# A change to a kernel

A Trainium2 kernel in raw Bass. Each change is traced through the code before it is run; then its result is given, and at the end why.

## The inputs

From the reference program:

~~~python
D_MODEL = 1024
BATCH = 1
SEQ = 512
DEPTH = 2
N_MIXERS = 2
SSM_GROUP = 16
SSM_GROUPS = D_MODEL // SSM_GROUP
SSM_STATE = 64
CONV_WIDTH = 3
FFN_HIDDEN = ((8 * D_MODEL + 3 * 256 - 1) // (3 * 256)) * 256
N_SSM_LAYERS = (DEPTH + 1) // 2
N_CONV_LAYERS = DEPTH // 2
RMS_EPS = 1e-6
DT_MIN = 1e-3
DT_MAX = 1e-1
N_ATTN_LAYERS = (DEPTH + 1) // 2
N_HGRN_LAYERS = DEPTH // 2
ATTN_HEAD_DIM = 64
ATTN_HEADS = D_MODEL // ATTN_HEAD_DIM
DILATED_PATTERNS = ((128, 1), (512, 4), (2048, 16))
N_GROUPS = len(DILATED_PATTERNS)
ROPE_THETA = 10000.0
HGRN_EXPAND = 128
HGRN_HEADS = D_MODEL // HGRN_EXPAND
HGRN_DK = HGRN_EXPAND
HGRN_DV = D_MODEL // HGRN_HEADS
HGRN_CHUNK = 64
D_FF = 4 * D_MODEL
LN_EPS = 1e-5
DEEPNORM_ALPHA = (2 * DEPTH) ** 0.25
DEEPNORM_BETA = (8 * DEPTH) ** -0.25
F32 = jnp.float32
_drawn_inputs = setup_inputs
def setup_inputs(seed=0):
    out = dict(first_inputs(seed))
    for name, value in second_inputs(seed + 1).items():
        if name != "x":
            out[name + "_2"] = value
    return out
def setup_inputs(seed=0):
    import zlib
    import numpy as np
    out = dict(_drawn_inputs(seed))
    spreads = {}
    factors = {'norm1_g': 4.498,
     'norm2_g': 6.319,
     'b_ada': 2.91,
     'ssm_a_re': 64.0,
     'ssm_a_im': 47.384,
     'ssm_log_step': 55.64,
     'ssm_b_re': 64.0,
     'ssm_b_im': 64.0,
     'ssm_c_re': 64.0,
     'ssm_c_im': 64.0,
     'final_g': 2.819,
     'hgrn_norm_g_2': 24.077,
     'lb_logits_2': 8.0}
    for name, (base, spread) in spreads.items():
        noise = np.random.default_rng([zlib.crc32(name.encode()), seed]).standard_normal(out[name].shape)
        drawn = base * np.exp(spread * noise) if base else spread * noise
        out[name] = __import__('jax').numpy.asarray(drawn.astype(out[name].dtype))
    for name, factor in factors.items():
        out[name] = (out[name] * factor).astype(out[name].dtype)
    return out
~~~

## The kernel

This version passes the check below. Parts that the changes do not touch are left out, as marked.

~~~python
import itertools
import math
from contextlib import ExitStack
import numpy as np
from concourse import mybir
from concourse.alu_op_type import AluOpType as ALU
F32 = mybir.dt.float32
F32R = mybir.dt.float32r
BF16 = mybir.dt.bfloat16
I32 = mybir.dt.int32
ACT = mybir.ActivationFunctionType
AX = mybir.AxisListType
P = 128
D = 1024
T = 512
KT = D // P
# ... lines 17 to 20 left out
CL = 8
NC_S5 = T // CL
# ... lines 23 to 25 left out
N_ADA_PE = 8
# ... lines 27 to 61 left out
    before = 0 if n == 1 else 10 + 12 * (n - 2)
# ... lines 63 to 67 left out
    before = 0 if n == 1 else 7 + 9 * (n - 2)
# ... lines 69 to 75 left out
def half_width(p):
    if P_CONV <= p < P_CONVO:
        return (4 * 384, 4 * 384)
    if P_ATTN <= p < P_ATTNO:
        return (4 * 384, 4 * 384)
    if P_HGRN <= p < P_HGRNO:
        return (2048, 2048) if p in (P_HGRN, P_HGRNO - 1) else (1024, 1024)
    if p in (P_FFN_A + 15, P_FFN_A + 16, P_FFN_B + 15, P_FFN_B + 16):
        return (2048, 1024)
    return (2048, 2048)
def build(nc, xT, xU, cT, cC, adap, adaw, bada, norms, s5a, s5bc, s5d, wstream, convw, lnp, hgn, lbl,
          rot, masks, hmask, consts, jsel, gsel, out):
    with ExitStack() as ctx:
        masks = masks.bitcast(BF16)
        def sem(name):
            return ctx.enter_context(nc.semaphore(name))
# ... lines 92 to 96 left out
        MODS = sb("MODS", [P, 96])
        NRM = sb("NRM", [P, 5, KT])
# ... lines 99 to 105 left out
        Rn = sb("Rn", [P, T])
# ... lines 107 to 112 left out
        PS = ctx.enter_context(nc.psum_tensor("PS", [P, 8, 512], F32))
# ... lines 114 to 116 left out
        etmp = sb("etmp", [P, 2, 8, 4, 16], c=s5)
# ... lines 118 to 121 left out
        AB_U = sb("AB_U", [P, 8, 16], c=s5)
        S5A = sb("S5A", [P, 3, 32], c=s5)
        BM = sb("BM", [P, 2, 64], c=s5)
        prmi = sb("prmi", [P, 32], I32, c=s5)
        XU = sb("XU", [P, 64, NC_S5], c=s5)
# ... lines 127 to 129 left out
        bada_s = sb("bada_s", [P, 48], c=s5)
# ... lines 131 to 133 left out
        PH = sb("PH", [P, 7, 32], c=s5)
# ... lines 135 to 137 left out
        ABg = sb("ABg", [P, 8, 16], c=s5)
        JS = sb("JS", [1, 8, P], c=s5)
        prm = sb("prm", [P, 24, 32], c=s5)
        AP_ = sb("AP_", [P, 2, 9, 32], c=s5)
        QP = sb("QP", [P, 2, 8, 32], c=s5)
        AB_f = sb("AB_f", [P, 2, KT], c=s5)
# ... lines 144 to 195 left out
        Hr = (Rn, HS1)
# ... lines 197 to 205 left out
        cv.close()
        consts_in = sem("consts_in")
        s5a_in, bc_in, c_in, cst_in = sem("s5a_in"), sem("bc_in"), sem("c_in"), sem("cst_in")
        land_in = [sem("land_in" + str(i)) for i in range(4)]
        ada_pe, rho_done = sem("ada_pe"), sem("rho_done")
        x_in = sem("x_in")
        xu_in = sem("xu_in")
        late_in = sem("late_in")
        raw_in = [sem("raw_in0"), sem("raw_in1")]
        ada2_in = [sem("ada2_in0"), sem("ada2_in1")]
        ada2_used, c2_in, c2_act = sem("ada2_used"), sem("c2_in"), sem("c2_act")
        split_h = sem("split_h")
        split_l = sem("split_l")
# ... lines 219 to 237 left out
        class Order:
            def __init__(self, eng, s):
                self.eng, self.s, self.n = eng, s, 0
            def step(self, ins):
                ins.then_inc(self.s, 1)
                self.n += 1
            def sync(self):
                self.eng.wait_ge(self.s, self.n)
            def link(self, ins):
                self.step(ins)
                self.sync()
        s5_s = {n: sem("s5_" + n) for n in (
            "fir", "mods", "cact", "ab", "sel", "rn", "ru", "abu", "tab", "e", "f", "tr", "ftc", "kx", "kf", "inc",
            "xin", "inter", "yi", "y", "gh", "gl", "xr", "us", "xu", "u", "f1", "row", "col", "rnp", "bb", "nc", "prm_a", "prm_v")}
# ... lines 252 to 314 left out
            "gl")}
        block = ctx.enter_context(nc.Block())
        def by_class(a):
# ... lines 318 to 323 stand in the diff
            return a.rearrange("p (r n) -> p n r", r=4)[:, 64 * h:64 * h + 64, :]
        def class_columns(a, h):
            return a.rearrange("p (r n) -> p r n", r=4)[:, :, 64 * h:64 * h + 64]
# ... lines 327 to 330 left out
        def _(sp):
            sp.dma_start(S5A[:, :, :], s5a).then_inc(s5a_in, 16)
            sp.dma_start(cs[:, :], cC).then_inc(c_in, 16)
            sp.dma_start(X[:, :, :], xT).then_inc(x_in, 16)
            sp.dma_start(cst[:, 0:3 * P], consts[:, :]).then_inc(cst_in, 16)
            for a in range(2):
                sp.dma_start(raw[:, a, :], adap[a]).then_inc(raw_in[a], 16)
            sp.dma_start(BC[:, :, :, :], s5bc).then_inc(bc_in, 16)
            for i in range(4):
                sp.dma_start(ada_land[i][:, :], adap[2 + i]).then_inc(land_in[i], 16)
            for dst, src in ((BM[:, :, :], hmask[:, 4 * P + T:].rearrange("p (x n) -> p x n", x=2)), (NRM[:, :, :], norms), (bada_s[:, :], bada[:, 0:48]),
                             (S5D[:, :], s5d), (GS[:, :], gsel), (JS[:, :, :], jsel)):
                sp.dma_start(dst, src).then_inc(consts_in, 16)
# ... lines 344 to 350 stand in the diff
                for h in range(2):
                    if isinstance(p, int) and p == 0:
                        sp.wait_ge(ada_pe, N_ADA_PE - 1 + h)
                    else:
                        sp.wait_ge(split_l, 2 * p - 1 + h)
                    sp.dma_start(raw[:, h, 0:widths[h]], wstream[p][:, h * HALF:h * HALF + widths[h]]).then_inc(raw_in[h], 16)
            def load_run(first, end):
                with sp.Fori(0, end - first) as i:
                    load(first + i, half_width(first))
            def load_swiglu(first):
                load_run(first, first + 15)
                load(first + 15, half_width(first + 15))
                load(first + 16, half_width(first + 16))
            load(0, half_width(0))
# ... lines 365 to 371 left out
            sp.wait_ge(hid_l, HID["C"])
            for dst, src in ((ROT[:, :, :], rot[:, :, :]), (MK[:, :, :], masks[:, :, :])):
                sp.dma_start(dst, src).then_inc(late_in, 16)
            load_run(P_ATTN + 2, P_ATTNO)
            load_run(P_ATTNO, P_FFN_C + 2)
            sp.wait_ge(nm_x, tiles_done(5, 7, 1))
            for dst, src in ((HM[:, :, :], hmask[:, 0:4 * P].rearrange("p (r k) -> p r k", r=4)), (RST[:, :], hmask[:, 4 * P:4 * P + T])):
                sp.dma_start(dst, src).then_inc(late_in, 16)
# ... lines 380 to 383 left out
            sp.wait_ge(nm_l, normed_done(8, 7, 0))
            sp.dma_start(out[:, :, half(0)], X[:, :, half(0)]).then_inc(out_done, 16)
            for k in range(0, KT, 2):
                sp.wait_ge(nm_l, normed_done(8, k + 1, 1))
                sp.dma_start(out[:, k:k + 2, half(1)], X[:, k:k + 2, half(1)]).then_inc(out_done, 16)
            sp.wait_ge(out_done, 16 * 5)
        @block.tensor
        def _(pe):
# ... lines 392 to 403 left out
            pe.wait_ge(cst_in, 16)
            for k in range(KT):
                pe.wait_ge(nm_sq, k + 1)
# ... lines 407 to 412 stand in the diff
                else:
                    pe.wait_ge(raw_in[k % 2], 16 if k < 2 else 32)
                    w = raw[:, k % 2, :]
                for a in range(4):
                    last = mm(PS[32 * a:32 * a + 32, 3, :], csb[:, k, :], w[:, a * T:(a + 1) * T], start=k == 0, stop=k == KT - 1, skip_group_check=True)
                last.then_inc(ada_pe, 1)
            pe.wait_ge(s5_s["row"], 1)
# ... lines 420 to 431 stand in the diff
                    pe.wait_ge(s5_s["ftc"], 2 * t + c)
                for i in range(4):
                    last = nc.tensor.transpose(PS[:, 1, i * P:(i + 1) * P], Ft[:, t % 2, c, i, :, :].rearrange("p j h -> p (j h)"), ident)
                last.then_inc(s5_s["tr"], 1)
            def s5_lags(t):
# ... lines 437 to 441 left out
                for c in range(2):
                    for e in range(2):
                        r = slice(64 * e, 64 * e + 64)
# ... lines 445 to 468 left out
            mm(PS[:, 5, P:2 * P], GS[:, 0:P], ABg[:, :, :].rearrange("p g a -> p (g a)"), start=True, stop=True).then_inc(s5_s["sel"], 1)
            pe.wait_ge(s5_s["abu"], 1)
            s5_increments(0)
            for t in range(KT):
# ... lines 473 to 479 left out
                if t:
                    pe.wait_ge(s5_s["yi"], t)
# ... lines 482 to 500 left out
                pe.wait_ge(s5_s["yi"], t + 1)
# ... lines 502 to 930 left out
        def _(act):
            o = Order(act, a_ord)
            A = nc.scalar.activation
            def squares(n, ks, h=None):
                c = slice(0, T) if h is None else half(h)
                for k in ks:
                    if n:
                        act.wait_ge(nm_x, tiles_done(n, k, h))
                    if n == 0 and k >= 2:
                        act.wait_ge(nm_mm, k - 1)
                    if n and k < 2:
                        act.wait_ge(nm_mm, 8 + 2 * (n - 1))
                    if n and k >= 3:
                        act.wait_ge(nm_sa, square_adds_done(n, k - 2, h))
                    A(SQA if n and k == 0 else sq[:, k % 2, c], X[:, k, c], ACT.Square).then_inc(nm_sq, 1)
            def rsqrt_estimate(n, h):
# ... lines 947 to 949 left out
                A(Rn[:, c], nv[:, 1, c], ACT.Exp, scale=-0.5).then_inc(nm_r0, 1)
# ... lines 951 to 968 left out
            def normed(n, h, ks, shift):
                c = half(h)
                for k in ks:
# ... lines 972 to 976 left out
                    if n < 8:
                        A(Hh[:, k, c], t, ACT.Identity, bias=shift(k)).then_inc(nm_h, 1)
                    if n in LN_INDEX:
                        A(X[:, k, c], t, ACT.Identity, bias=shift(k)).then_inc(nm_xb if n < 8 else nm_l, 1)
            def norm(n, shift=None):
# ... lines 982 to 988 left out
                squares(n, (4, 5), 1)
                normed(n, 0, (2, 3), shift)
                squares(n, (6, 7), 1)
# ... lines 992 to 998 left out
                normed(n, 1, range(KT), shift)
                if n in LN_INDEX and n < 8:
# ... lines 1001 to 1014 stand in the diff
            A(yv[:, :], PS[:, 5, :], ACT.Square).then_inc(nm_r0, 1)
            act.wait_ge(bc_in, 16)
            nc.scalar.mul(nC[:, :, :, :], BC[:, 2:4, :, :], -1.0).then_inc(s5_s["nc"], 1)
            act.wait_ge(s5_s["prm_v"], 2)
            nc.scalar.copy(RHO[:, :, 1:], prm[:, 12, :].rearrange("p (i o) -> p i o", o=1).broadcast_to([P, 32, NC_S5 - 1])).then_inc(rho_done, 1)
            act.wait_ge(s5_s["rn"], 1)
            nc.scalar.copy(PS[:, 2, :], Rn[:, :]).then_inc(s5_s["rnp"], 1)
            act.wait_ge(ada_pe, N_ADA_PE)
# ... lines 1023 to 1030 left out
                    act.wait_ge(s5_s["kx"], t - 1)
                nc.scalar.copy(Bb[:, t % 2].rearrange("p c (i h) -> p c i h", i=4), Ft[:, t % 2, :, :, 0, :]).then_inc(s5_s["bb"], 1)
            def s5_u(t):
# ... lines 1034 to 1039 stand in the diff
                last.then_inc(s5_s["u"], 1)
            s5_ft(0)
            s5_uu(0)
            s5_u(0)
            s5_uu(1)
            for t in range(KT):
# ... lines 1046 to 1050 left out
                nc.scalar.copy(Yi[:, :, :, :].rearrange("p j g h -> p g j h"),
                               PS[:, 5, :].rearrange("p (g j h) -> p g j h", g=4, j=8)).then_inc(s5_s["yi"], 1)
# ... lines 1053 to 1062 left out
            for j in range(4):
# ... lines 1064 to 1079 left out
                if j < 3:
                    act.wait_ge(hid_t, 2 * j + 2)
                    act.sem_inc(free_act, 1)
# ... lines 1083 to 1098 left out
            act.sem_inc(free_act, 1)
# ... lines 1100 to 1105 left out
            def act_free(n_hid_t):
                act.wait_ge(hid_t, n_hid_t)
                act.sem_inc(free_act, 1)
# ... lines 1109 to 1123 left out
            def down_pair(p):
                ahead(p)
                act.sem_inc(free_act, 1)
# ... lines 1127 to 1165 left out
            def attn_exp(un, r):
                for h in range(2):
                    act.wait_ge(at_s["max"], 8 * un + 2 * r + h + 1)
                    j = 2 * (r % 2) + h
                    A(Pr[h][:, :], Pr[h][:, :], ACT.Exp, bias=sm[:, 0, j:j + 1], scale=-1.0, accum_out=sm[:, 1, j:j + 1]).then_inc(at_s["p"], 1)
# ... lines 1171 to 1187 left out
            def attn_v0(un):
                for i, lo, hi in ((9, 0, 4), (10, 4, 6)):
                    act.wait_ge(at_s["v0x"], 2 * un + i - 8)
                    nc.scalar.copy(V0[:, lo:hi, :].rearrange("p j e -> p (j e)"), PS[:, attn_bank(un, i), 0:(hi - lo) * P]).then_inc(at_s["v0"], 1)
            for un in range(8):
                p = P_ATTN + 3 * un
                for i in range(9):
                    if i == 0:
                        if un:
                            attn_v12(un - 1, 8)
                            attn_v0(un - 1)
                            act.sem_inc(free_act, 3)
# ... lines 1200 to 1214 left out
            act.sem_inc(free_act, 2)
# ... lines 1216 to 1222 left out
            act.sem_inc(free_act, 1)
            act.sem_inc(free_act, 1)
# ... lines 1225 to 1306 left out
            act.sem_inc(free_act, P_HGRNO - P_HGRN)
            hg_core(3, P_HGRNO + 1, None)
            act.sem_inc(free_act, 1)
# ... lines 1310 to 1314 left out
        def _(dve):
            o = Order(dve, v_ord)
            V_ = nc.vector
            TT, TS, STT = V_.tensor_tensor, V_.tensor_scalar, V_.scalar_tensor_tensor
            link, step, sync = o.link, o.step, o.sync
            def low(p, widths):
                s = p % 2
                for h in range(2):
                    dve.wait_ge(split_h, 2 * p + h + 1)
                    w = w_high(p, h, widths[h]).bitcast(F32)
                    TT(w_low(p, h, widths[h]), raw[:, h, 0:widths[h]], w, ALU.subtract).then_inc(split_l, 1)
            def low_half(p, h):
                dve.wait_ge(split_h, 2 * p + h + 1)
                w = half_width(p)[h]
                TT(w_low(p, h, w), raw[:, h, 0:w], w_high(p, h, w).bitcast(F32), ALU.subtract).then_inc(split_l, 1)
            def ahead(p):
                if p + 1 < N_PAIRS:
                    low(p + 1, half_width(p + 1))
            def newton(r, v, a, b):
                link(TT(a, r, r, ALU.mult))
                link(STT(b, a, -0.5, v, ALU.mult, ALU.mult))
# ... lines 1336 to 1384 stand in the diff
            step(V_.memset(RHO[:, :, 0:1], 0.0))
            step(V_.memset(CS[:, 0, :, 0:1], 1.0))
            step(V_.memset(Xin[:, :, :, 0:1], 0.0))
            link(V_.memset(CS[:, 1, :, 0:1], 0.0))
# ... lines 1389 to 1392 left out
            link(TS(rot_s[:, 1], SH[:, :, :], -2.0, 1.0, ALU.mult, ALU.add))
            ar, ai = AP_[:, 0, :, :], AP_[:, 1, :, :]
            step(V_.memset(ar[:, 0, :], 1.0))
# ... lines 1396 to 1425 stand in the diff
                def both(a):
                    return a.rearrange("p (o i) c -> p o i c", o=1).broadcast_to([P, 2, w, n])
                y = rot_s[:, :, k + 1, lo:hi].rearrange("p x (i o) -> p x i o", o=1).broadcast_to([P, 2, w, n])
                p0 = PS[:, 6:8, :].rearrange("p b n -> p (b n)")[:, 0:2 * w * n].rearrange("p (x i c) -> p x i c", x=2, i=w)
                p1 = ct[:, 0:2 * w * n].rearrange("p (x i c) -> p x i c", x=2, i=w)
                step(TT(p0, both(CS[:, 0, lo:hi, 0:n]), y, ALU.mult))
                link(TT(p1, both(CS[:, 1, lo:hi, 0:n]), y, ALU.mult))
                step(TT(CS[:, 0, lo:hi, n:2 * n], p0[:, 1], p1[:, 0], ALU.subtract))
                link(TT(CS[:, 1, lo:hi, n:2 * n], p0[:, 0], p1[:, 1], ALU.add))
            dve.wait_ge(nm_mm, 8)
            TS(PS[:, 7, :], PS[:, 7, :], RMS_EPS, None, ALU.add).then_inc(nm_v, 1)
# ... lines 1437 to 1439 left out
            link(STT(yv[:, :], yv[:, :], -0.5, PS[:, 7, :], ALU.mult, ALU.mult))
            STT(Rn[:, :], yv[:, :], 1.5, PS[:, 5, :], ALU.add, ALU.mult).then_inc(s5_s["rn"], 1)
            dve.wait_ge(s5_s["rn"], 1)
            def s5_u(t):
                if t >= 2:
                    dve.wait_ge(s5_s["fir"], t - 1)
                STT(u_s[:, t % 2, :], X[:, t, :], AB_f[:, 0, t:t + 1], PS[:, 2, :], ALU.mult, ALU.mult).then_inc(s5_s["xr"], 1)
# ... lines 1447 to 1452 stand in the diff
                dve.wait_ge(s5_s["kx"], t + 1)
                if t:
                    dve.wait_ge(s5_s["fir"], t)
                link(TT(Kf[:, :, :], PS[:, 3, :].rearrange("p (l n) -> p l n", l=8), BM[:, 0:1, :].broadcast_to([P, 8, 64]), ALU.mult))
                STT(Kf[:, 0, :], BM[:, 1, :], S5D[:, t:t + 1], Kf[:, 0, :], ALU.mult, ALU.add).then_inc(s5_s["kf"], 1)
            def s5_f1(t):
# ... lines 1459 to 1466 stand in the diff
                TT(Ft[:, b, 1], p0, p1, ALU.add).then_inc(s5_s["f1"], 1)
                dve.wait_ge(s5_s["f1"], t + 1)
            fl = "p i c -> p (i c)"
            def s5_states(t):
                def twice(a):
                    return a.rearrange("p (o n) -> p o n", o=1).broadcast_to([P, 2, 4 * NC_S5])
# ... lines 1473 to 1476 left out
                step(TT(Q, S, co, ALU.mult))
                step(TT(rt[:, :, :], S, si, ALU.mult))
                sync()
                step(TT(Q[:, 0], Q[:, 0], rt[:, 1], ALU.add))
                step(TT(Q[:, 1], Q[:, 1], rt[:, 0], ALU.subtract))
                sync()
                for c in range(2):
                    step(V_.tensor_tensor_scan(S[:, c], rho, Q[:, c], 0.0, ALU.mult, ALU.add))
                sync()
                step(TT(Q, S, co, ALU.mult))
                step(TT(rt[:, :, :], S, si, ALU.mult))
# ... lines 1488 to 1491 left out
                step(TT(Xin[:, 0, :, 1:], q[0], r2[1], ALU.subtract))
                step(TT(Xin[:, 1, :, 1:], q[1], r2[0], ALU.add))
                sync()
                dve.sem_inc(s5_s["xin"], 1)
            def s5_low(t):
                dve.wait_ge(s5_s["gh"], t + 1)
                TT(Gl[:, t, :], PS[:, 7, :], Gh[:, t, :].bitcast(F32), ALU.subtract).then_inc(s5_s["gl"], 1)
# ... lines 1499 to 1532 stand in the diff
                    s5_uu(t + 2)
                if t + 2 < KT:
# ... lines 1535 to 1542 stand in the diff
                for m in range(2):
                    w = adab[:, a % 2, m * D:(m + 1) * D]
                    x = 2 * ADA2[a] + m
                    ins = STT(w, w, 1.0, c_act2[:, :], ALU.mult, ALU.mult, accum_out=MODS[:, x:x + 1])
                    if m:
                        ins.then_inc(ada2_used, 1)
                    else:
                        step(ins)
            def add_square(n, k, h=0):
                f = first_halved(n)
                c = slice(0, T) if k < f else half(h)
# ... lines 1554 to 1557 left out
            for j in range(4):
# ... lines 1559 to 1567 left out
                if j == 3:
                    link(TT(MODS[:, 24:40], MODS[:, 24:40], bada2[:, 8:24], ALU.add))
                    link(STT(AM[:, 1, :], MODS[:, 32:40], 1.0, NRM[:, 1, :], ALU.add, ALU.mult))
                    dve.sem_inc(s5_s["mods"], 1)
# ... lines 1572 to 1578 left out
                for m in range(2):
# ... lines 1580 to 1582 left out
                    STT(tmp[:, 2 + m, :], v, MODS[:, 16 + t:17 + t], tmp[:, m, :], ALU.mult, ALU.mult).then_inc(hid_f, 1)
                    dve.wait_ge(hid_f, t + 1)
                    TT(X[:, t, :], X[:, t, :], tmp[:, 2 + m, :], ALU.add).then_inc(nm_x, 1)
                dve.sem_inc(free_dve, 1)
            def gated_tile(m, h):
                p, t, c = P_SSM + 3, 6 + m, half(h)
                dve.wait_ge(hid_t, 6 + 2 * h + m + 1)
                STT(tmp[:, 2 + m, c], half_tile(p, h, 2 * m), MODS[:, 16 + t:17 + t], tmp[:, m, c], ALU.mult, ALU.mult).then_inc(hid_f, 1)
                dve.wait_ge(hid_f, 6 + 2 * h + m + 1)
                TT(X[:, t, c], X[:, t, c], tmp[:, 2 + m, c], ALU.add).then_inc(nm_x, 1)
            NORM = {
# ... lines 1594 to 1602 left out
            def rstd(n, h):
                gain, bias, eps = NORM[n]
                ln, b, c = LN_INDEX.get(n), norm_bank(n, h), half(h)
                if ln is not None:
# ... lines 1607 to 1610 left out
                    STT(nv[:, 2, c], PS[:, b, c], eps, nv[:, 0, c], ALU.add, ALU.add).then_inc(nm_v, 1)
                    for k in range(AHEAD):
                        step(TT(tmp[:, k % 4, c], X[:, k, c], mu[:, c], ALU.subtract))
                else:
                    dve.wait_ge(nm_mm, 8 + halves_done(n, h))
                    TS(nv[:, 2, c], PS[:, b, c], eps, None, ALU.add).then_inc(nm_v, 1)
                dve.wait_ge(nm_r0, 1 + halves_done(n, h))
                newton(Rn[:, c], nv[:, 2, c], nv[:, 0, c], nv[:, 1, c])
            def scaled(n, k, h):
                gain, bias, eps = NORM[n]
                c = half(h)
                t = tmp[:, k % 4, c]
                if n in LN_INDEX:
# ... lines 1624 to 1627 left out
                    STT(t, t, gain(k), Rn[:, c], ALU.mult, ALU.mult).then_inc(nm_t, 1)
                elif bias is None:
                    STT(X[:, k, c], X[:, k, c], gain(k), Rn[:, c], ALU.mult, ALU.mult).then_inc(nm_t, 1)
                else:
                    STT(t, X[:, k, c], gain(k), Rn[:, c], ALU.mult, ALU.mult).then_inc(nm_t, 1)
            def lowp(n, k, h):
                if n == 8:
                    return
                gain, bias, eps = NORM[n]
# ... lines 1637 to 1639 left out
                if bias is None:
                    TT(class_half(Hl[:, k, :], h), X[:, k, c].rearrange("p (n r) -> p n r", r=4), class_half(hh, h), ALU.subtract).then_inc(nm_l, 1)
                else:
                    STT(Hl[:, k, c], tmp[:, k % 4, c], bias(k), hh[:, c], ALU.add, ALU.subtract).then_inc(nm_l, 1)
# ... lines 1644 to 1660 left out
            dve.sem_inc(free_dve, 1)
# ... lines 1662 to 1664 left out
            def last_down(p, n, add):
# ... lines 1666 to 1702 left out
                dve.sem_inc(free_dve, 1)
# ... lines 1704 to 1712 left out
            def hidden_out(t, g):
                dve.wait_ge(hid_h, t + 1)
                TT(Gl[:, g, :], tmp[:, t % 4, :], Gh[:, g, :].bitcast(F32), ALU.subtract).then_inc(hid_l, 1)
            def up_swiglu(p, g0):
# ... lines 1717 to 1723 left out
                dve.sem_inc(free_dve, 1)
# ... lines 1725 to 1728 left out
            def down(p, m0, add, final=None, ln=False, fetch=True):
# ... lines 1730 to 1747 left out
                dve.sem_inc(free_dve, 1)
            def gated(g2):
                return lambda k, ps, c: STT(X[:, k, c], ps, MODS[:, g2 + k:g2 + k + 1], X[:, k, c], ALU.mult, ALU.add)
            def swiglu(p0, g2, n):
                p = p0
                for tiles in DFF_CHUNKS0:
# ... lines 1754 to 1762 left out
                    for d in range(2):
                        if tiles == DFF_CHUNKS0[2] and d == 1:
                            if n == 2:
# ... lines 1766 to 1769 left out
                                dve.sem_inc(s5_s["mods"], 1)
# ... lines 1771 to 1777 left out
            def gated2(g2):
                def add(k, ps, c):
                    for m in range(2):
                        STT(X[:, k + m, c], ps[:, m, :], MODS[:, g2 + k + m:g2 + k + m + 1], X[:, k + m, c], ALU.mult, ALU.add).then_inc(nm_x, 1)
# ... lines 1782 to 1790 left out
            def deepnorm2(first, n_xb=0):
                def add(k, ps, c):
# ... lines 1793 to 1795 left out
                    if first:
                        STT(x, x, ALPHA, ps, ALU.mult, ALU.add).then_inc(nm_x, 2)
# ... lines 1798 to 1800 left out
            def sq_relu(p0, n):
                for ci in range(4):
                    for j in range(2):
# ... lines 1804 to 1809 left out
                        dve.sem_inc(free_dve, 1)
# ... lines 1811 to 1821 left out
            TT(LB[:, 2, :], LB[:, 1, :], LB[:, 0, :], ALU.subtract).then_inc(lb_diff, 1)
            link(V_.memset(CVb[:, 0:2], 0.0))
            for j in range(8):
# ... lines 1825 to 1836 left out
                dve.sem_inc(free_dve, 1)
                dve.wait_ge(hid_h, t + 1)
                TT(Gl[:, j, :], tmp[:, 3, :], Gh[:, j, :].bitcast(F32), ALU.subtract).then_inc(hid_l, 1)
# ... lines 1840 to 1864 left out
            def attn_max(un, r):
                dve.wait_ge(at_s["s"], 4 * un + r + 1)
                for h in range(2):
                    j = 2 * (r % 2) + h
                    V_.tensor_tensor_reduce(Pr[h][:, :], PS[:, 4 + h, :], MK[:, r, :], -0.125, 3.0e38, ALU.add, ALU.min, sm[:, 0, j:j + 1]).then_inc(at_s["max"], 1)
            def attn_weights(un, r):
                for h in range(2):
# ... lines 1872 to 1874 left out
                    TS(Pr[h][:, :], Pr[h][:, :], sm[:, 1, j:j + 1], None, ALU.mult).then_inc(at_s["pn"], 1)
            def attn_out(un):
# ... lines 1877 to 1880 left out
                TT(Gl[:, un, :].rearrange("p (n r) -> p r n", r=4), src, hi.bitcast(F32), ALU.subtract).then_inc(at_s["otl"], 1)
            for un in range(8):
# ... lines 1883 to 1894 left out
                dve.sem_inc(free_dve, 3 if un < 7 else 2)
# ... lines 1896 to 1902 left out
            dve.sem_inc(free_dve, 1)
# ... lines 1904 to 1908 left out
            def hg_gates(un):
                for h in range(2):
# ... lines 1911 to 1913 left out
                    TS(Hf[h][:, :], Hf[h][:, :], oml, lb, ALU.mult, ALU.add).then_inc(hg_s["f"], 1)
                    dve.wait_ge(hg_s["sf"], 4 * un + 2 * h + 2)
                    TS(Hkd[h][:, :], Hemb[h][:, :], oml, None, ALU.mult).then_inc(hg_s["k1"], 1)
                if 0 < un < 3:
                    low_next(P_HGRN + 3 * un + 2)
                for h in range(2):
                    g = 2 * un + h
                    dve.wait_ge(hg_s["ln"], g + 1)
                    V_.tensor_tensor_scan(Hb[h][:, :], RST[:, :], Hf[h][:, :], 0.0, ALU.mult, ALU.add).then_inc(hg_s["b"], 1)
                    dve.wait_ge(hg_s["b"], g + 1)
                    bb = Hb[h][:, :].rearrange("p (c i) -> p c i", i=64)
                    TT(Hf[h][:, :].rearrange("p (c i) -> p c i", i=64), bb[:, :, 63:64].broadcast_to([P, 8, 64]), bb, ALU.subtract).then_inc(hg_s["bd"], 1)
# ... lines 1926 to 2002 left out
        def _(pool):
            g_ = nc.gpsimd
            n = [0]
            def link(ins):
                ins.then_inc(pord, 1)
                n[0] += 1
                pool.wait_ge(pord, n[0])
# ... lines 2010 to 2021 left out
            def s5_e(t):
                b, i0 = t % 2, 4 * t
                def coef(c):
                    return AP_[:, c, 1:, i0:i0 + 4].rearrange("p j (i o) -> p j i o", o=1).broadcast_to([P, 8, 4, 16])
# ... lines 2026 to 2053 left out
def layout(x, c, norm1_g, norm2_g, w_ada, b_ada, ssm_a_re, ssm_a_im, ssm_log_step, ssm_b_re, ssm_b_im, ssm_c_re, ssm_c_im,
# ... lines 2055 to 2144 left out
    ang = (np.arange(T, dtype=f)[:, None] * inv.astype(f)[None, :]).astype(f)
# ... lines 2146 to 2193 left out
~~~

## The check

Each version is built for the chip and then run in the instruction-level simulator with its race detector on. The run must end, and the outputs must be finite and agree with the reference within bounds. A version can fail by a data race, a semaphore race, a deadlock, NaN or inf, wrong values, a read of memory that it has not written, or a refusal by the build. The simulator fills memory that was never written with NaN and refuses most reads of bytes that still belong to an earlier tile.

## Change 1, to the kernel above

~~~diff
--- before.py
+++ after.py
@@ -318,6 +318,9 @@
             return a.rearrange("p (r n) -> p n r", r=4)
         def qcoef(t, c):
             return QP[:, c, :, 4 * t:4 * t + 4].rearrange("p j (i o) -> p i j o", o=1).broadcast_to([P, 4, 8, 16])
+        QPP = PS[:, 0, 0:384].rearrange("p (c j i) -> p c j i", c=2, j=8)
+        def qcoef_ps(t, c):
+            return QPP[:, c, :, 4 * t - 8:4 * t - 4].rearrange("p j (i o) -> p i j o", o=1).broadcast_to([P, 4, 8, 16])
         def bmat(t, c):
             return BC[:, c, 4 * t:4 * t + 4, :].rearrange("p i (o h) -> p i o h", o=1).broadcast_to([P, 4, 8, 16])
         def class_half(a, h):
@@ -344,7 +347,8 @@
             for a in range(6, N_ADA_PE):
                 sp.wait_ge(ada_pe, a - 5)
                 sp.dma_start(raw[:, a % 2, :], adap[a]).then_inc(raw_in[a % 2], 16)
-            sp.dma_start(XU[:, :, :], xU).then_inc(xu_in, 16)
+            for g in (slice(0, 16), slice(16, 64)):
+                sp.dma_start(XU[:, g, :], xU[:, g, :]).then_inc(xu_in, 16)
             for dst, src in ((LNP[:, :, :], lnp), (CW[:, :, :], convw), (HG[:, :], hgn), (LB[:, 0:2, :], lbl)):
                 sp.dma_start(dst, src).then_inc(late_in, 16)
             def load(p, widths):
@@ -407,6 +411,13 @@
                 mm(PS[:, 7, :], ones_d, sq[:, k % 2, :], start=k == 0, stop=k == KT - 1).then_inc(nm_mm, 1)
             pe.wait_ge(s5_s["cact"], 1)
             for k in range(N_ADA_PE):
+                if k == N_ADA_PE - 2:
+                    pe.wait_ge(consts_in, 16 * 6)
+                    pe.wait_ge(s5_s["rn"], 1)
+                    rr = Rn[0:1, :].rearrange("p (c j) -> p j c", j=CL)
+                    for j in range(CL):
+                        last = mm(PS[:, 5, 0:NC_S5], JS[:, j, :], rr[:, j, :], start=j == 0, stop=j == CL - 1)
+                    last.then_inc(s5_s["ru"], 1)
                 if 2 <= k < 6:
                     pe.wait_ge(land_in[k - 2], 16)
                     w = ada_land[k - 2][:, :]
@@ -420,12 +431,6 @@
             for j in range(4):
                 last = mm(PS[:, 4, 4 * j:4 * j + 4], arow[:, j * P:(j + 1) * P], ident.rearrange("p (a x) -> p a x", a=4)[:, :, 0], start=True, stop=True)
             last.then_inc(s5_s["col"], 1)
-            pe.wait_ge(consts_in, 16 * 6)
-            pe.wait_ge(s5_s["rn"], 1)
-            rr = Rn[0:1, :].rearrange("p (c j) -> p j c", j=CL)
-            for j in range(CL):
-                last = mm(PS[:, 5, 0:NC_S5], JS[:, j, :], rr[:, j, :], start=j == 0, stop=j == CL - 1)
-            last.then_inc(s5_s["ru"], 1)
             def s5_transposes(t, c):
                 pe.wait_ge(s5_s[("f", "f1")[c]], t + 1)
                 if t or c:
@@ -1001,14 +1006,14 @@
                     act.wait_ge(nm_xb, 16 * (LN_INDEX[n] + 1))
             act.wait_ge(c_in, 16)
             A(csb[:, :, :], cs[:, :].rearrange("p (k o) -> p k o", o=1).broadcast_to([P, KT, 32]), ACT.Silu).then_inc(s5_s["cact"], 1)
+            nc.scalar.preload_act_table(ACT.Sin)
             act.wait_ge(x_in, 16)
-            squares(0, range(4))
-            nc.scalar.preload_act_table(ACT.Sin)
+            squares(0, range(2))
             act.wait_ge(s5_s["prm_v"], 1)
             A(PS[:, 0, 0:224], PH[:, :, :].rearrange("p k i -> p (k i)"), ACT.Sin).then_inc(s5_s["prm_a"], 1)
             A(SH[:, :, :], PH[:, :, :], ACT.Sin, scale=0.5).then_inc(s5_s["prm_a"], 1)
-            squares(0, range(4, KT))
             nc.scalar.preload_act_table_set("natural_log_exp_and_others")
+            squares(0, range(2, KT))
             act.wait_ge(nm_v, 1)
             o.link(A(yv[:, :], PS[:, 7, :], ACT.Ln))
             o.link(A(PS[:, 5, :], yv[:, :], ACT.Exp, scale=-0.5))
@@ -1034,6 +1039,8 @@
                 act.wait_ge(s5_s["xr"], t + 1)
                 A(u_s[:, t % 2, :], u_s[:, t % 2, :], ACT.Identity, bias=AB_f[:, 1, t:t + 1]).then_inc(s5_s["us"], 1)
             def s5_uu(t):
+                if t == 0:
+                    act.wait_ge(s5_s["abu"], 1)
                 act.wait_ge(s5_s["xu"], t + 1)
                 for g in range(8):
                     last = A(U_s[:, t % 2, g, :], U_s[:, t % 2, g, :], ACT.Identity, scale=AB_U[:, g, t:t + 1], bias=AB_U[:, g, 8 + t:9 + t])
@@ -1336,49 +1343,64 @@
                 link(STT(r, b, 1.5, r, ALU.add, ALU.mult))
             dve.wait_ge(s5a_in, 16)
             pr = [prm[:, i, :] for i in range(24)]
-            def exp_acc(dst, x):
-                n, r, q, m = pr[12], pr[13], pr[14], pr[15]
-                link(TS(m, x, -87.3, None, ALU.is_ge))
-                link(TS(r, x, -87.0, 88.0, ALU.max, ALU.min))
-                link(TS(q, r, 1.0 / math.log(2.0), 12582912.0, ALU.mult, ALU.add))
-                link(TS(n, q, -12582912.0, None, ALU.add))
-                link(STT(r, n, -0.693359375, r, ALU.mult, ALU.add))
-                link(STT(r, n, 2.12194440e-4, r, ALU.mult, ALU.add))
-                link(TS(q, r, 1.0 / 5040, 1.0 / 720, ALU.mult, ALU.add))
-                for cf in (1.0 / 120, 1.0 / 24, 1.0 / 6, 0.5, 1.0, 1.0):
-                    link(TT(q, q, r, ALU.mult))
-                    link(TS(q, q, cf, None, ALU.add))
-                link(TS(prmi[:, :], n, 127.0, 8388608.0, ALU.add, ALU.mult))
-                link(TT(q, q, prmi[:, :].bitcast(F32), ALU.mult))
-                link(TT(dst, q, m, ALU.mult))
+            MAGIC = 12582912.0
+            n, r, q, m, s = pr[12], pr[13], pr[14], pr[15], pr[7]
             lr, dt, li = pr[0], pr[1], S5A[:, 1, :]
-            link(TS(lr, S5A[:, 0, :], -1e-4, None, ALU.min))
-            exp_acc(dt, S5A[:, 2, :])
-            link(TT(pr[2], lr, dt, ALU.mult))
-            exp_acc(pr[3], pr[2])
-            link(TT(pr[4], li, dt, ALU.mult))
-            link(TS(pr[5], pr[4], 1.0 / (2 * math.pi), 12582912.0, ALU.mult, ALU.add))
-            link(TS(pr[5], pr[5], -12582912.0, None, ALU.add))
+            step(TS(lr, S5A[:, 0, :], -1e-4, None, ALU.min))
+            step(TS(m, S5A[:, 2, :], -87.3, None, ALU.is_ge))
+            link(TS(r, S5A[:, 2, :], -87.0, 88.0, ALU.max, ALU.min))
+            step(TT(pr[17], lr, lr, ALU.mult))
+            link(TS(q, r, 1.0 / math.log(2.0), MAGIC, ALU.mult, ALU.add))
+            step(TT(pr[16], li, li, ALU.mult))
+            link(TS(n, q, -MAGIC, None, ALU.add))
+            step(TT(pr[17], pr[17], pr[16], ALU.add))
+            link(STT(r, n, -0.693359375, r, ALU.mult, ALU.add))
+            step(V_.reciprocal(pr[17], pr[17]))
+            link(STT(r, n, 2.12194440e-4, r, ALU.mult, ALU.add))
+            step(TS(prmi[:, :], n, 127.0, 8388608.0, ALU.add, ALU.mult))
+            link(TS(q, r, 1.0 / 5040, 1.0 / 720, ALU.mult, ALU.add))
+            step(TT(s, m, prmi[:, :].bitcast(F32), ALU.mult))
+            link(TT(q, q, r, ALU.mult))
+            for cf in (1.0 / 120, 1.0 / 24, 1.0 / 6, 0.5, 1.0):
+                link(STT(q, q, cf, r, ALU.add, ALU.mult))
+            link(STT(dt, q, 1.0, s, ALU.add, ALU.mult))
             c1, c2 = 6.28125, 2 * math.pi - 6.28125
             c2h = float(np.float32(np.round(c2 * 2 ** 20) / 2 ** 20))
-            def reduce_angle(dst, n, x):
-                link(STT(dst, n, -c1, x, ALU.mult, ALU.add))
-                link(STT(dst, n, -c2h, dst, ALU.mult, ALU.add))
-                link(STT(dst, n, -(c2 - c2h), dst, ALU.mult, ALU.add))
-            reduce_angle(pr[6], pr[5], pr[4])
-            step(TS(PH[:, 0, :], pr[6], 3.1415925, -3.1415925, ALU.min, ALU.max))
+            x, ang, trn = pr[2], pr[6], pr[5]
+            turns, angles = prm[:, 18:24, :], PH[:, 1:7, :]
+            step(TT(x, lr, dt, ALU.mult))
+            link(TT(pr[4], li, dt, ALU.mult))
+            step(TS(m, x, -87.3, None, ALU.is_ge))
+            step(TS(r, x, -87.0, 88.0, ALU.max, ALU.min))
+            link(TS(trn, pr[4], 1.0 / (2 * math.pi), MAGIC, ALU.mult, ALU.add))
+            step(TS(q, r, 1.0 / math.log(2.0), MAGIC, ALU.mult, ALU.add))
+            link(TS(trn, trn, -MAGIC, None, ALU.add))
+            step(TS(n, q, -MAGIC, None, ALU.add))
+            link(STT(ang, trn, -c1, pr[4], ALU.mult, ALU.add))
+            step(STT(r, n, -0.693359375, r, ALU.mult, ALU.add))
+            link(STT(ang, trn, -c2h, ang, ALU.mult, ALU.add))
+            step(STT(r, n, 2.12194440e-4, r, ALU.mult, ALU.add))
+            link(STT(ang, trn, -(c2 - c2h), ang, ALU.mult, ALU.add))
+            step(TS(prmi[:, :], n, 127.0, 8388608.0, ALU.add, ALU.mult))
+            step(TS(q, r, 1.0 / 5040, 1.0 / 720, ALU.mult, ALU.add))
             for k in range(1, 7):
-                step(TS(PH[:, k, :], pr[6], float(2 ** (k + 2)), None, ALU.mult))
+                step(TS(PH[:, k, :], ang, float(2 ** (k + 2)), None, ALU.mult))
+            step(TS(PH[:, 0, :], ang, 3.1415925, -3.1415925, ALU.min, ALU.max))
             sync()
-            turns, angles = prm[:, 12:18, :], PH[:, 1:7, :]
-            link(TS(turns, angles, 1.0 / (2 * math.pi), 12582912.0, ALU.mult, ALU.add))
-            link(TS(turns, turns, -12582912.0, None, ALU.add))
-            reduce_angle(angles, turns, angles)
+            step(TT(s, m, prmi[:, :].bitcast(F32), ALU.mult))
+            step(TT(q, q, r, ALU.mult))
+            link(TS(turns, angles, 1.0 / (2 * math.pi), MAGIC, ALU.mult, ALU.add))
+            step(STT(q, q, 1.0 / 120, r, ALU.add, ALU.mult))
+            link(TS(turns, turns, -MAGIC, None, ALU.add))
+            step(STT(q, q, 1.0 / 24, r, ALU.add, ALU.mult))
+            link(STT(angles, turns, -c1, angles, ALU.mult, ALU.add))
+            step(STT(q, q, 1.0 / 6, r, ALU.add, ALU.mult))
+            link(STT(angles, turns, -c2h, angles, ALU.mult, ALU.add))
+            step(STT(q, q, 0.5, r, ALU.add, ALU.mult))
+            link(STT(angles, turns, -(c2 - c2h), angles, ALU.mult, ALU.add))
             TS(angles, angles, 3.1415925, -3.1415925, ALU.min, ALU.max).then_inc(s5_s["prm_v"], 1)
-            step(TT(pr[17], lr, lr, ALU.mult))
-            link(TT(pr[18], li, li, ALU.mult))
-            link(TT(pr[17], pr[17], pr[18], ALU.add))
-            link(V_.reciprocal(pr[17], pr[17]))
+            link(STT(q, q, 1.0, r, ALU.add, ALU.mult))
+            link(STT(pr[3], q, 1.0, s, ALU.add, ALU.mult))
             link(TT(pr[12], pr[3], pr[3], ALU.mult))
             link(TT(pr[12], pr[12], pr[12], ALU.mult))
             TT(pr[12], pr[12], pr[12], ALU.mult).then_inc(s5_s["prm_v"], 1)
@@ -1396,30 +1418,38 @@
             step(V_.memset(ai[:, 0, :], 0.0))
             step(TT(ar[:, 1, :], pr[3], cos, ALU.mult))
             link(TT(ai[:, 1, :], pr[3], sin, ALU.mult))
-            def cmul(dr, di, xr, xi, yr, yi, t0, t1):
-                step(TT(t0, xr, yr, ALU.mult))
-                link(TT(t1, xi, yi, ALU.mult))
-                link(TT(t0, t0, t1, ALU.subtract))
-                step(TT(t1, xr, yi, ALU.mult))
-                link(TT(di, xi, yr, ALU.mult))
-                step(TT(di, di, t1, ALU.add))
-                link(V_.tensor_copy(dr, t0))
-            link(TS(pr[16], ar[:, 1, :], -1.0, None, ALU.add))
-            step(TT(pr[18], pr[16], lr, ALU.mult))
-            link(TT(pr[19], ai[:, 1, :], li, ALU.mult))
-            link(TT(pr[18], pr[18], pr[19], ALU.add))
-            link(TT(QP[:, 0, 0, :], pr[18], pr[17], ALU.mult))
-            step(TT(pr[18], ai[:, 1, :], lr, ALU.mult))
-            link(TT(pr[19], pr[16], li, ALU.mult))
-            link(TT(pr[18], pr[18], pr[19], ALU.subtract))
-            link(TT(QP[:, 1, 0, :], pr[18], pr[17], ALU.mult))
+            part = etmp[:, :, :, :, :].rearrange("p c l i h -> p (c l i h)").rearrange("p (x j i) -> p x j i", x=4, i=32)
+            def products4(xr, xi, yr, yi, n):
+                step(TT(part[:, 0, 0:n], xr, yr, ALU.mult))
+                step(TT(part[:, 1, 0:n], xi, yi, ALU.mult))
+                step(TT(part[:, 2, 0:n], xr, yi, ALU.mult))
+                link(TT(part[:, 3, 0:n], xi, yr, ALU.mult))
+            def sums2(dr, di, n):
+                step(TT(dr, part[:, 0, 0:n], part[:, 1, 0:n], ALU.subtract))
+                link(TT(di, part[:, 2, 0:n], part[:, 3, 0:n], ALU.add))
             def rep(x, n):
                 return x.rearrange("p (o i) -> p o i", o=1).broadcast_to([P, n, 32])
-            for lo, n in ((1, 1), (1, 2), (1, 4)):
-                cmul(ar[:, n + 1:2 * n + 1, :], ai[:, n + 1:2 * n + 1, :], ar[:, 1:n + 1, :], ai[:, 1:n + 1, :],
-                     rep(ar[:, n, :], n), rep(ai[:, n, :], n), prm[:, 16:16 + n, :], prm[:, 20:20 + n, :])
-            cmul(QP[:, 0, 1:8, :], QP[:, 1, 1:8, :], ar[:, 1:8, :], ai[:, 1:8, :], rep(QP[:, 0, 0, :], 7), rep(QP[:, 1, 0, :], 7),
-                 etmp[:, 0, 0:7, 0:2, :].rearrange("p m a h -> p m (a h)"), etmp[:, 1, 0:7, 0:2, :].rearrange("p m a h -> p m (a h)"))
+            def square(n):
+                products4(ar[:, 1:n + 1, :], ai[:, 1:n + 1, :], rep(ar[:, n, :], n), rep(ai[:, n, :], n), n)
+            def squared(n):
+                sums2(ar[:, n + 1:2 * n + 1, :], ai[:, n + 1:2 * n + 1, :], n)
+            step(TS(pr[16], ar[:, 1, :], -1.0, None, ALU.add))
+            square(1)
+            step(TT(pr[18], pr[16], lr, ALU.mult))
+            step(TT(pr[19], ai[:, 1, :], li, ALU.mult))
+            step(TT(pr[20], ai[:, 1, :], lr, ALU.mult))
+            step(TT(pr[21], pr[16], li, ALU.mult))
+            squared(1)
+            step(TT(pr[18], pr[18], pr[19], ALU.add))
+            step(TT(pr[20], pr[20], pr[21], ALU.subtract))
+            square(2)
+            step(TT(QP[:, 0, 0, :], pr[18], pr[17], ALU.mult))
+            step(TT(QP[:, 1, 0, :], pr[20], pr[17], ALU.mult))
+            squared(2)
+            square(4)
+            squared(4)
+            products4(ar[:, 1:8, :], ai[:, 1:8, :], rep(QP[:, 0, 0, :], 7), rep(QP[:, 1, 0, :], 7), 7)
+            sums2(QP[:, 0, 1:8, :], QP[:, 1, 1:8, :], 7)
             dve.sem_inc(s5_s["tab"], 1)
             def double(k, lo, hi):
                 n, w = 1 << k, hi - lo
@@ -1447,6 +1477,8 @@
             def s5_uu(t):
                 if t >= 2:
                     dve.wait_ge(s5_s["inc"], t - 1)
+                if t == 2:
+                    dve.wait_ge(xu_in, 32)
                 TT(U_s[:, t % 2], XU[:, 8 * t:8 * t + 8, :], PS[:, 0, 448:].rearrange("p (o c) -> p o c", o=1).broadcast_to([P, 8, NC_S5]),
                    ALU.mult).then_inc(s5_s["xu"], 1)
             def s5_kf(t):
@@ -1459,8 +1491,9 @@
                 b = t % 2
                 p0 = PS[:, 6, :].rearrange("p (i j h) -> p i j h", i=4, j=8)
                 p1 = rt[:, :, :].rearrange("p x n -> p (x n)").rearrange("p (i j h) -> p i j h", i=4, j=8)
-                step(TT(p0, qcoef(t, 0), bmat(t, 1), ALU.mult))
-                link(TT(p1, qcoef(t, 1), bmat(t, 0), ALU.mult))
+                coef = qcoef_ps if t >= 2 else qcoef
+                step(TT(p0, coef(t, 0), bmat(t, 1), ALU.mult))
+                link(TT(p1, coef(t, 1), bmat(t, 0), ALU.mult))
                 if t >= 2:
                     dve.wait_ge(s5_s["tr"], 2 * t - 2)
                     dve.wait_ge(s5_s["bb"], t - 1)
@@ -1499,34 +1532,40 @@
             dve.wait_ge(bc_in, 16)
             s5_f1(0)
             double(4, 0, 32)
+            dve.wait_ge(s5_s["ru"], 1)
+            step(V_.tensor_copy(PS[:, 0, 448:], PS[:, 5, 0:NC_S5]))
             double(5, 0, 16)
             dve.wait_ge(consts_in, 16 * 6)
             dve.wait_ge(s5_s["col"], 1)
-            link(TT(MODS[:, 0:16].rearrange("p (a j) -> p j a", a=4), PS[:, 4, 0:16].rearrange("p (j a) -> p j a", j=4),
-                    bada_s[:, 0:16].rearrange("p (a j) -> p j a", a=4), ALU.add))
-            step(V_.tensor_copy(AB_f[:, 1, :], MODS[:, 0:8]))
-            link(STT(AB_f[:, 0, :], MODS[:, 8:16], 1.0, NRM[:, 0, :], ALU.add, ALU.mult))
-            TT(ABg[:, :, :], AB_f[:, :, :].rearrange("p (o a) t -> p o (a t)", o=1).broadcast_to([P, 8, 16]),
+            sums, bias = PS[:, 4, 0:16].rearrange("p (j a) -> p j a", j=4), bada_s[:, 0:16].rearrange("p (a j) -> p j a", a=4)
+            step(TT(PS[:, 4, 40:48].rearrange("p (a j) -> p j a", a=2), sums[:, :, 0:2], bias[:, :, 0:2], ALU.add))
+            link(TT(PS[:, 4, 24:32].rearrange("p (a j) -> p j a", a=2), sums[:, :, 2:4], bias[:, :, 2:4], ALU.add))
+            link(STT(PS[:, 4, 32:40], PS[:, 4, 24:32], 1.0, NRM[:, 0, :], ALU.add, ALU.mult))
+            step(V_.tensor_copy(AB_f[:, :, :].rearrange("p a t -> p (a t)"), PS[:, 4, 32:48]))
+            TT(ABg[:, :, :], PS[:, 4, 32:48].rearrange("p (o x) -> p o x", o=1).broadcast_to([P, 8, 16]),
                GS[:, P:].rearrange("p (g o) -> p g o", o=1).broadcast_to([P, 8, 16]), ALU.mult).then_inc(s5_s["ab"], 1)
+            dve.wait_ge(xu_in, 16)
+            s5_uu(0)
+            dve.wait_ge(s5_s["sel"], 1)
+            V_.tensor_copy(AB_U[:, :, :].rearrange("p g a -> p (g a)"), PS[:, 5, P:2 * P]).then_inc(s5_s["abu"], 1)
+            sync()
             dve.wait_ge(s5_s["rnp"], 1)
             dve.wait_ge(x_in, 16)
             s5_u(0)
-            dve.wait_ge(s5_s["ru"], 1)
-            dve.wait_ge(s5_s["sel"], 1)
-            step(V_.tensor_copy(AB_U[:, :, :].rearrange("p g a -> p (g a)"), PS[:, 5, P:2 * P]))
-            link(V_.tensor_copy(PS[:, 0, 448:], PS[:, 5, 0:NC_S5]))
-            dve.sem_inc(s5_s["abu"], 1)
-            dve.wait_ge(xu_in, 16)
-            s5_uu(0)
             double(5, 16, 32)
+            link(V_.tensor_copy(QPP[:, :, :, :], QP[:, :, :, 8:32]))
             s5_uu(1)
             dve.wait_ge(rho_done, 1)
             s5_states(0)
             s5_f1(1)
             for t in range(KT):
-                s5_kf(t)
+                if t < KT - 1:
+                    s5_kf(t)
                 if t:
                     s5_low(t - 1)
+                if t == KT - 1:
+                    s5_kf(t)
+                    low(0, half_width(0))
                 if t + 1 < KT:
                     s5_u(t + 1)
                 if t + 2 < KT:
@@ -1535,8 +1574,6 @@
                     s5_f1(t + 2)
                 if t + 1 < KT:
                     s5_states(t + 1)
-                if t == KT - 2:
-                    low(0, half_width(0))
             s5_low(KT - 1)
             def ada2(a):
                 dve.wait_ge(ada2_in[a % 2], 16 * (a // 2 + 1))
~~~

### Trace

1. The diff, hunk by hunk.
- A PSUM view `QPP` (bank 0, columns 0:384) and `qcoef_ps`.
- The `XU` load becomes two DMAs, groups 0:16 and 16:64, each adding 16 to `xu_in`.
- The PE `ru` matmuls (bank 5, columns 0:64) move into the ada loop at k == 6; the old block goes.
- ACT: table preloads and squares reordered; `s5_uu(0)` gains a wait on `abu`.
- DVE: exponentials and angle reduction interleaved (`prm`, `prmi`, `PH`).
- DVE: complex powers through `part`, a view of `etmp`.
- DVE `s5_uu`: `xu_in` 32 at t == 2; `s5_f1` reads `qcoef_ps` for t >= 2.
- DVE: modulation through PS bank 4 columns 24:48, early `ru` copy, early `s5_uu(0)`, `QPP` copy, `low(0)` moved.

2. `QPP`: 2*8*24 = 384 columns, filled from `QP[:, :, :, 8:32]`. For t = 2 the slice is 0:4, which is QP 8:12; for t = 7 it is 20:24, which is QP 28:32. The copy is a `link`, before `s5_f1(2)`. Columns 448: are disjoint. The sine results in 0:224 are last read by `double(5, 16, 32)`, which comes just before the copy, and QP is finished at `tab`. Each `TT` has one PSUM input (`coef`) and one SBUF input (`bmat`), which the Trainium skill permits. Some PE bank uses are among the left-out lines, so a clash on bank 0 cannot be tested.

3. The `XU` load. SP issues in sequence, with no wait between:
`for g in (slice(0, 16), slice(16, 64)): sp.dma_start(XU[:, g, :], xU[:, g, :]).then_inc(xu_in, 16)`.
The first reader is DVE: `dve.wait_ge(xu_in, 16)` then `s5_uu(0)`, which reads `XU[:, 0:8, :]`; `s5_uu(1)` reads 8:16. Both belong to the first DMA.
Does 16 prove that the first DMA landed? Each DMA spans 128 partitions and runs on up to 16 engines, each posting +1 when its own share lands. The Trainium skill's DMA page (why a DMA increments by 16) warns that with two DMAs in flight on one semaphore the wait for the first can pass on the second's early completions. Example: 15 engines finish both pieces while one lags: the count is 30 with one share of group 0:16 missing. A count of 16 can be 12 from the first DMA and 4 from the second.
Is there another wait that covers it? Before that point DVE waits on `consts_in`, `col`, `ru` and others. `consts_in` belongs to earlier DMAs and proves nothing about `XU`. `col` follows ada_pe, which needs adap loads 6 and 7, issued before `XU`; it does not wait for `XU`. Nothing printed orders the second DMA behind the first. The later `dve.wait_ge(xu_in, 32)` at t == 2 is sound, since 32 is the total, but it comes after `s5_uu(0)` and `s5_uu(1)`. In the earlier version one DMA fed `xu_in`, so 16 was its full count. This is a wait that different increments can meet.

4. Compare the other shared semaphores. `consts_in` is waited at 16*6, the full count. `raw_in[a]` for a = 6 and 7 is issued only after `ada_pe` 1 and 2, when PE has already seen the previous 16. `land_in` has one semaphore per load. So the `xu_in` pattern stands out among these.

5. PE at k == 6: does the wait on `rn` close a cycle? `rn` comes from DVE after `nm_mm` 8, which PE finished before the ada loop, and after ACT's Ln/Exp chain. ACT's `squares(0, range(2, KT))` waits `nm_mm` and `prm_v` 1, neither needing ada. SP issues the constants before its `ada_pe` waits, so `consts_in` 96 arrives. No cycle. Bank 5 was last read by the DVE `STT` that increments `rn`, so the write is ordered. The ada groups stay in bank 3, so the `start` in bank 5 clears none of their bits.

6. `abu`: ACT's `s5_uu(0)` waits `abu` 1, which DVE raises after `sel`; `sel` needs `ab`, raised before. DVE meanwhile does `s5_uu(0)`, needing only `XU` and PS bank 0, where the `ru` copy is covered by the links in `double(5, 0, 16)`. PE waits `abu` before `s5_increments(0)`, and the bank 5 read of the `ru` columns precedes it. Closes.

7. Exponential arithmetic. Old: q*r + c for six constants. New: q*r, then (q + c)*r for 1/120, 1/24, 1/6, 0.5, 1.0, then (q + 1)*s with s = m*2^n. Expanded, the same polynomial. `s` is `pr[7]`; `turns` moved to 18:24, clear of `pr[12]` to `pr[17]`. Every `sync` waits for the whole step count, so each intervening `link` covers the earlier `step`. `prmi` is read one `link` after its write, in both passes. Closes.

8. Complex powers. `part` has 4*8*32 = 1024 floats, equal to `etmp`'s 2*8*4*16. n = 1 gives power 2, n = 2 gives 3 and 4, n = 4 gives 5 to 8; each `products4` ends in a `link` before the sums read it, and each `sums2` ends in a `link` before `part` is rewritten. `pr[16]` is covered by the link in `square(1)`. `tab` follows the last link. Closes.

9. Modulation. Columns 40:48 hold the shift (a = 0, 1), 24:32 the raw scale (a = 2, 3), 32:40 the scale; the copy of 32:48 puts scale in `AB_f[:, 0]` and shift in `AB_f[:, 1]`. Both sides are in p j a order. The copy is stepped, and `sync()` comes before `s5_u(0)` reads `AB_f`. Closes.

10. `low(0)` and `s5_kf(7)` now follow `s5_low(6)`. Whether PE needs `kf` 8 before producing tile 6's output lies in left-out lines; `yi` t + 1 is waited within trip t, which suggests tile 6 is independent. No fault shown.

11. Ranking: the only fault the printed lines establish is `dve.wait_ge(xu_in, 16)` with two unordered DMAs feeding `xu_in`, reached early in the S5 section. The arithmetic and the PE move hold up. The forecast is a semaphore race reported on `xu_in`; an unseen PSUM or ordering clash is the lesser alternative.

Verdict before the run: it fails with a semaphore race (chance of passing: 10 in 100).

### Result

The version failed with a semaphore race.

~~~text
SemaphoreRace: DVE (I-19000) waits for semaphore $112 xu_in >= 16, which can be met by SP (I-73) (incremented it to 16) and also by SP (I-74) (incremented it to 32): on hardware the wait may pass after either.
~~~

## Trying a fix

Step 3 of the trace found this fault. SP (I-73) and SP (I-74) are the two `XU` pieces, and the DVE wait `xu_in >= 16` can be met by a mixture of their increments. A repair must order the second piece's increments after the first piece's full 16; an SP wait does so without another semaphore.

~~~diff
--- before.py
+++ after.py
@@ -348,6 +348,7 @@
                 sp.wait_ge(ada_pe, a - 5)
                 sp.dma_start(raw[:, a % 2, :], adap[a]).then_inc(raw_in[a % 2], 16)
-            for g in (slice(0, 16), slice(16, 64)):
-                sp.dma_start(XU[:, g, :], xU[:, g, :]).then_inc(xu_in, 16)
+            sp.dma_start(XU[:, 0:16, :], xU[:, 0:16, :]).then_inc(xu_in, 16)
+            sp.wait_ge(xu_in, 16)
+            sp.dma_start(XU[:, 16:64, :], xU[:, 16:64, :]).then_inc(xu_in, 16)
             for dst, src in ((LNP[:, :, :], lnp), (CW[:, :, :], convw), (HG[:, :], hgn), (LB[:, 0:2, :], lbl)):
                 sp.dma_start(dst, src).then_inc(late_in, 16)
~~~

SP now issues groups 16:64 only after all 16 increments of groups 0:16 have arrived, so a DVE count of 16 proves the first piece landed, and 32 remains the total. The new SP wait depends only on a DMA already issued, so it adds no cycle. The main risk is a fault that the first one hid, likely in PSUM bank 0 or 4 against left-out PE lines; the printed orderings make a pass more likely. Chance of passing: 77 in 100.

The patched version passed the check.

The run confirms that the race on `xu_in` is gone and that no other fault showed in the simulator; the patched version was not run on a chip. The patch cures the fault with more order than needed. It gives up the overlap of the two `XU` pieces, and SP's later loads also queue behind the new wait. A separate semaphore for groups 16:64, awaited at `t == 2`, would keep the overlap. So the sentence before the patch that a repair "must order" the second piece's increments goes too far: with a semaphore for each piece no such order is needed.

## Why change 1 failed

The deciding rule is in the Trainium skill's DMA page: each participating engine finishes independently, so with two DMAs in flight on one semaphore a partial sum proves neither. An increment that a wait did not count is safe when it is ordered after the wait, or after the increments that the wait counted. In change 1 the second `XU` DMA's increments were ordered after neither; the patch orders them after the first DMA's 16. Before the change a single DMA fed `xu_in`, so 16 was its total.

Results on a chip could be wrong: DVE may read `XU` partitions that have not landed. The same page reports stale partitions on trn2 from this sharing. This kernel on a chip: not run.

The trace in hindsight. The forecast was right, and step 3 decided it.

One slip, without effect on the verdict: step 7 says "`prmi` is read one `link` after its write, in both passes". That holds in the first pass only. In the second, the write is followed by eight further steps (`q`, six `PH` multiplies, one clamp) and then `sync()`, before `s` reads it; that is ordered as well.

Step 10 rested on left-out lines, and step 2 left possible bank 0 clashes open for the same reason. The patched version keeps the `QPP` copy and the later `low(0)` and passed, which settles both for the simulator. The trace named no second fault.

To carry over. When one DMA is split into several on the same semaphore, compare every wait with the sum of all increments that can be in flight; a wait for less than that sum is sound only if the increments it does not count are ordered after the wait or after the increments it counts. Otherwise give each piece its own semaphore, or wait for the full sum.
